# A change to a kernel

A Trainium2 kernel in raw Bass. Each change is traced through the code before it is run; then its result is given, and at the end why.

## The inputs

From the reference program:

~~~python
D_MODEL = 2048
BATCH = 1
SEQ = 256
DEPTH = 2
D_MIX = D_MODEL
D_POOL = D_MIX // 2
POOL_WINDOWS = (2, 4, 8, 16)
N_POOL_GROUPS = len(POOL_WINDOWS)
POOL_C = D_POOL // N_POOL_GROUPS
N_HEADS = 8
NOPE_DIM = 128
ROPE_DIM = 64
V_DIM = 128
D_ATT = N_HEADS * V_DIM
Q_LORA = D_MODEL // 4
KV_LORA = D_MODEL // 4
ROPE_THETA = 10000.0
Q_BLOCK = 128
D_IN = D_POOL + Q_LORA + KV_LORA + ROPE_DIM
D_FF = 5632
CONV_W = 3
PLE_DIM = 256
EPS = 1e-6
kernel_name = 'hybrid_pool_mla_convffn_ple'
_drawn_inputs = setup_inputs
def setup_inputs(seed: int = 0) -> dict:
    key = jax.random.key(seed)
    ks = jax.random.split(key, 24)
    f32 = jnp.float32
    def nrm(k, shape, fan_in):
        return jax.random.normal(k, shape, f32) * (fan_in ** -0.5)
    def gain(k, shape):
        return 1.0 + 0.02 * jax.random.normal(k, shape, f32)
    return {
        'x': jax.random.normal(ks[0], (BATCH, SEQ, D_MODEL), f32),
        'p': jax.random.normal(ks[1], (DEPTH, BATCH, SEQ, PLE_DIM), f32),
        'positions': jnp.broadcast_to(jnp.arange(SEQ, dtype=jnp.int32), (BATCH, SEQ)),
        'norm_mix_g': gain(ks[2], (DEPTH, D_MODEL)),
        'w_in': nrm(ks[3], (DEPTH, D_MODEL, D_IN), D_MODEL),
        'pool_w': nrm(ks[4], (DEPTH, N_POOL_GROUPS, POOL_C, POOL_C), POOL_C),
        'pool_scale': gain(ks[5], (DEPTH, D_POOL)),
        'q_norm_g': gain(ks[6], (DEPTH, Q_LORA)),
        'w_uq': nrm(ks[7], (DEPTH, Q_LORA, N_HEADS * (NOPE_DIM + ROPE_DIM)), Q_LORA),
        'kv_norm_g': gain(ks[8], (DEPTH, KV_LORA)),
        'w_ukv': nrm(ks[9], (DEPTH, KV_LORA, N_HEADS * (NOPE_DIM + V_DIM)), KV_LORA),
        'w_out': nrm(ks[10], (DEPTH, D_MIX, D_MODEL), D_MIX),
        'norm_ffn_g': gain(ks[11], (DEPTH, D_MODEL)),
        'w_up': nrm(ks[12], (DEPTH, D_MODEL, 2 * D_FF), D_MODEL),
        'conv_w': nrm(ks[13], (DEPTH, CONV_W, D_FF), CONV_W),
        'conv_b': 0.01 * jax.random.normal(ks[14], (DEPTH, D_FF), f32),
        'w_down': nrm(ks[15], (DEPTH, D_FF, D_MODEL), D_FF),
        'norm_ple_g': gain(ks[16], (DEPTH, D_MODEL)),
        'w_ple': nrm(ks[17], (DEPTH, PLE_DIM, D_MODEL), PLE_DIM),
        'w_ple_gate': nrm(ks[18], (DEPTH, D_MODEL, D_MODEL), D_MODEL),
        'final_norm_g': gain(ks[19], (D_MODEL,)),
    }
def setup_inputs(seed=0):
    import zlib
    import numpy as np
    out = dict(_drawn_inputs(seed))
    spreads = {}
    factors = {'norm_mix_g': 3.844,
     'pool_scale': 3.944,
     'q_norm_g': 8.0,
     'kv_norm_g': 8.0,
     'norm_ffn_g': 3.499,
     'conv_b': 8.0,
     'norm_ple_g': 8.0,
     'final_norm_g': 2.917}
    for name, (base, spread) in spreads.items():
        noise = np.random.default_rng([zlib.crc32(name.encode()), seed]).standard_normal(out[name].shape)
        drawn = base * np.exp(spread * noise) if base else spread * noise
        out[name] = __import__('jax').numpy.asarray(drawn.astype(out[name].dtype))
    for name, factor in factors.items():
        out[name] = (out[name] * factor).astype(out[name].dtype)
    return out
~~~

## The kernel

This version passes the check below. Parts that the changes do not touch are left out, as marked.

~~~python
from contextlib import ExitStack
import numpy as np
import concourse.bass as bass
from concourse import mybir
P = 128
F32 = mybir.dt.float32
F32R = mybir.dt.float32r
I32 = mybir.dt.int32
ACT = mybir.ActivationFunctionType
ALU = mybir.AluOpType
POOL_WINDOWS = (2, 4, 8, 16)
HEADS, NOPE, ROPE, VDIM = 8, 128, 64, 128
# ... lines 13 to 17 left out
RAW_SLOTS = 4
HALF_SLOTS = 6
AHEAD = 4
POOL_SETUP = 44 + 4 * len(POOL_WINDOWS) + 4 * len(POOL_WINDOWS)
DVE_REDUCED = 18
# ... lines 23 to 28 stand in the diff
    units = d_ff // BLK
    kt = d_model // P
    per_block = kt // 4
    c, chunk = 0, {}
    for name, n in (("cq", per_block), ("ckr", 6), ("pool", 2 * per_block), ("uq", 3),
                    ("ukv", 4), ("poolw", 1), ("out", n_blk * per_block), ("ffn", units * 3 * per_block),
                    ("ple", n_blk * per_block + 2)):
        chunk[name] = c
# ... lines 37 to 48 stand in the diff
    for name, n in (("cq", 1), ("pool", 2)):
        for i in range(n):
            last[block[name] + i] = 2 * (chunk[name] + (i + 1) * per_block) - 1
    last[block["ckv"]] = 2 * chunk["ckr"] + 5
    last[block["kr"]] = 2 * chunk["ckr"] + 11
    last[block["qrope"]] = 2 * chunk["uq"] + 1
    last[block["qnope"] + 1] = 2 * chunk["uq"] + 5
    last[block["knope"] + 1] = 2 * chunk["ukv"] + 3
# ... lines 57 to 63 stand in the diff
    for i in range(n_blk):
        last[block["ple"] - n_blk + i] = 2 * (chunk["ple"] - n_blk + i) + 1
    return dict(last=last, n_blk=n_blk, units=units, kt=kt, chunk=chunk, chunks=c, block=block, blocks=b, job=job, jobs=j)
def head_jobs(first):
# ... lines 68 to 79 left out
def build(nc, x, p, positions, norm_mix_g, w_in, pool_w, pool_scale, q_norm_g, w_uq, kv_norm_g, w_ukv,
          w_out, norm_ffn_g, w_up, conv_w, conv_b, w_down, norm_ple_g, w_ple, w_ple_gate, final_norm_g, out):
    L, D, _ = w_in.shape
    S = x.shape[1]
# ... lines 84 to 87 left out
    TT = S // P
    plan = layer_plan(D, D_FF)
    N_BLK, UNITS, KT = plan["n_blk"], plan["units"], plan["kt"]
    CH, BL, JB = plan["chunk"], plan["block"], plan["job"]
    CHUNKS, BLOCKS, JOBS = plan["chunks"], plan["blocks"], plan["jobs"]
    LKT = LORA // P
    PKT = D_POOL // P
    UNIT_CHUNKS = 3 * (KT // 4)
    UNIT_HALVES = 2 * UNIT_CHUNKS
    SCALE = float(NOPE + ROPE) ** -0.5
    LW = (LORA + ROPE) // 2
    KVR = LORA - LW
# ... lines 100 to 108 stand in the diff
    TAP = [POOL_S + PKT + t * FKT for t in range(3)]
    BIAS = TAP[2] + FKT
# ... lines 111 to 114 left out
    with ExitStack() as ctx:
        def sb(name, shape, dt=F32, scope=ctx):
            return scope.enter_context(nc.sbuf_tensor(name, shape, dt))
        def sem(name):
            return ctx.enter_context(nc.semaphore(name))
# ... lines 120 to 122 left out
        rstd = {n: rstds[:, i, :] for i, n in enumerate(("mix", "q", "kv", "ffn", "ple", "final"))}
        band_lo = sb("band_lo", [P, len(POOL_WINDOWS), 16], F32R)
# ... lines 125 to 131 stand in the diff
        mask = sb("mask", [P, 2 * P])
        band_hi = sb("band_hi", [P, len(POOL_WINDOWS), 3 * P], F32R)
        krt = (sb("krt_hi", [P, 2, S], F32R), sb("krt_lo", [P, 2, S], F32R))
# ... lines 135 to 156 left out
        with ExitStack() as scope:
# ... lines 158 to 168 left out
            qrt = (sb("qrt_hi", [P, HEADS // 2, S], F32R, scope=scope),
                   sb("qrt_lo", [P, HEADS // 2, S], F32R, scope=scope))
            with ExitStack() as early:
                up_ = (sb("upool_hi", [P, TT, BLK], F32R, scope=early),
                       sb("upool_lo", [P, TT, BLK], F32R, scope=early))
# ... lines 174 to 187 stand in the diff
        with ExitStack() as scope:
            fin_g = sb("fin_g", [P, D], scope=scope)
        acc = [ctx.enter_context(nc.psum_tensor(f"acc{i}", [P, 2, BLK], F32)) for i in range(2)]
        tps = ctx.enter_context(nc.psum_tensor("tps", [P, T_BANKS, BLK], F32))
# ... lines 192 to 197 left out
        w_used = sem("w_used")
        pair_ready = sem("pair_ready")
        acc_free = [sem(f"acc_free{i}") for i in range(2)]
        t_ready = sem("t_ready")
        t_done = sem("t_done")
# ... lines 203 to 219 left out
        rstd_done = sem("rstd_done")
# ... lines 221 to 230 left out
        qk_hi = sem("qk_hi")
# ... lines 232 to 234 left out
        e_done = sem("e_done")
        p_rec = sem("p_rec")
# ... lines 237 to 242 stand in the diff
        tanh_done = sem("tanh_done")
        g_done = sem("g_done")
# ... lines 245 to 254 left out
        DIFF = 2 * LKT
# ... lines 256 to 263 left out
            n = LATE[i % len(LATE)] // 2 * LW if 0 <= i < 2 * len(LATE) else HALF
            return (m % 2) * n, n
# ... lines 266 to 271 stand in the diff
            cols = slice(j * BLK, (j + 1) * BLK)
            eng.dma_start(h[:, :, cols], x.rearrange("o (t p) n -> p (o t) n", p=P)[:, :, cols]).then_inc(
# ... lines 274 to 276 left out
        def _(sp):
            def load(l, c, pieces):
                slot = c % RAW_SLOTS
                sp.wait_ge(lo_done, 2 * CHUNKS * l + 2 * c + 2)
                sp.sem_inc(slot_seen, 1)
                src, width, shape = pieces
                dst = raw[:, slot, 0:width]
                if shape is not None:
                    dst = dst.rearrange("p (a b) -> p a b", b=shape)
                sp.dma_start(dst, src).then_inc(raw_landed[slot], 16)
# ... lines 287 to 381 left out
        def _(pool):
# ... lines 383 to 436 left out
            def factor(done, src, dst, n_terms, step0, halved=False):
# ... lines 438 to 454 left out
                ins.then_inc(rstd_done, 1)
            STEPS = 4 + 2 + 2 + 4 + 5
            p_v = p.rearrange("l o (t p) n -> l p (o t) n", p=P)
            pool.sem_inc(rstd_done, 1)
            with pool.Fori(0, L) as l:
# ... lines 460 to 462 left out
                factor(5 * l + 1, sumsq_lat[:, 0, :], rstd["q"], C_LORA, STEPS * l + 4)
                pool.wait_ge(sq_lat_done, 2 * TT * l + 2 * TT)
# ... lines 465 to 471 stand in the diff
                pool.tensor_tensor(xa[1][:, 0:4, :], conv[:, :, :], xa[0][:, 0:4, :].bitcast(F32),
                                   ALU.subtract).then_inc(g_lo, 1)
# ... lines 474 to 476 left out
            pool.dma_start(fin_g[:, :], final_norm_g.rearrange("(o n) -> o n", o=1).broadcast_to([P, D])).then_inc(
# ... lines 478 to 480 left out
            pool.wait_ge(lo_done, 2 * CHUNKS * L + 2 * RAW_SLOTS)
            for t in range(TT):
                pool.tensor_tensor(h_g[:, t, :], h[:, t, 0:2 * BLK], fin_g[:, 0:2 * BLK], ALU.mult).then_inc(
                    fin_gained, 1)
            pool.wait_ge(rstd_done, 5 * L + 1)
# ... lines 486 to 503 left out
        def _(act):
# ... lines 505 to 513 left out
            def split(l, m):
                c = m // 2
                if m % (2 * CHUNKS) == 0:
                    act.wait_ge(first_landed, l * 16 + (m // (2 * CHUNKS) * 16 + 16))
# ... lines 518 to 520 left out
                act.wait_ge(w_used, l * (2 * CHUNKS) + m + 1)
                at, n = span(m)
                copy(w_hi[:, half_of(m), 0:n], raw[:, c % RAW_SLOTS, at:at + n], ACT.Copy).then_inc(hi_done, 1)
            def steps(l, a, b):
                for m in range(a, b):
# ... lines 526 to 532 stand in the diff
                ins.then_inc(done, 1)
            def mix_job(l, i):
                gained(l, JB["mix"] + i, xa, 2 * i, G_MIX + 2 * i, hT_hi)
# ... lines 536 to 545 left out
            copy(sin[:, :, :], red[:, 0], ACT.Sin).then_inc(act_setup, 1)
            copy(cos[:, :, :], red[:, 1], ACT.Sin).then_inc(act_setup, 1)
# ... lines 548 to 559 left out
            def whole(l, b, bank, dst, done):
                copy(dst, acc[b % 2][:, bank, :], ACT.Copy).then_inc(done, 1)
            with act.Fori(0, L) as l:
# ... lines 563 to 579 left out
                def latent(i):
# ... lines 581 to 587 left out
                    else:
                        for t in range(TT):
                            copy(kr_in[:, t, :], acc[b % 2][:, t, KVR:LW], ACT.Copy,
                                 scale=rstd["mix"][:, t:t + 1]).then_inc(kr_out, 1)
                        for t in range(TT):
                            copy(lat[:, i, t, LW:LORA], acc[b % 2][:, t, 0:KVR], ACT.Copy,
                                 scale=rstd["mix"][:, t:t + 1]).then_inc(acc_free[b % 2], 1)
                    for t in range(TT):
                        act.wait_ge(acc_free[b % 2], BLOCKS * l + 2 * (b // 2 + 1) + t + 1)
# ... lines 597 to 607 left out
                for t in range(TT):
                    copy(lat[:, 1, t, 0:LW], acc[b % 2][:, t, 0:LW], ACT.Copy,
                         scale=rstd["mix"][:, t:t + 1]).then_inc(acc_free[b % 2], 1)
# ... lines 611 to 617 stand in the diff
                for i in range(2):
                    gained(l, JB["ckv"] + i, xb, LAT_KV + 2 * i, G_KV + 2 * i, lat_hi)
                steps(l, 26, 28)
                def pooled(i):
                    b = BL["pool"] + i
                    block_ready(act, l, b)
                    for t in range(TT):
                        copy(up_[0][:, t, :], acc[b % 2][:, t, :], ACT.Copy,
                             scale=rstd["mix"][:, t:t + 1]).then_inc(upool_hi, 1)
# ... lines 627 to 633 stand in the diff
                pooled(0)
# ... lines 635 to 639 left out
                def qk(b, kt, number=None):
                    if number is None:
                        block_ready(act, l, b)
# ... lines 643 to 649 stand in the diff
                diffs(1)
                steps(l, 42, 44)
                qk(BL["knope"], K_T, 2)
                qk(BL["knope"] + 1, K_T + 4)
# ... lines 654 to 660 stand in the diff
                for i in range(2):
# ... lines 662 to 669 left out
                def pool_rows(n):
                    b = BL["poolw"] + n
                    block_ready(act, l, b)
                    for k in range(4):
                        kt = 4 * n + k
                        copy(xb[0][:, kt, :], acc[b % 2][:, k // 2, (k % 2) * S:(k % 2 + 1) * S], ACT.Copy,
                             scale=scalar_of(POOL_S + kt)).then_inc(ypool_hi, 1)
                for i in range(HEADS + 2):
                    if i == 0:
                        pool_rows(0)
# ... lines 680 to 689 stand in the diff
                        copy(prob[:, i % 2, 0:P], prob[:, i % 2, 0:P], ACT.Exp, bias=nmx[:, i % 2, 0:1],
                             scale=SCALE, accum_out=psums[:, i % 2, 0:1])
                        copy(prob[:, i % 2, P:3 * P], prob[:, i % 2, P:3 * P], ACT.Exp, bias=nmx[:, i % 2, 1:2],
                             scale=SCALE, accum_out=psums[:, i % 2, 1:2]).then_inc(e_done, 1)
# ... lines 694 to 715 left out
                def split_u(l, v, m):
# ... lines 717 to 720 left out
                    act.wait_ge(w_used, l * (2 * CHUNKS) + v * UNIT_HALVES + (m + 1))
                    copy(w_hi[:, half_of(m), :], raw[:, c % RAW_SLOTS, (m % 2) * HALF:(m % 2 + 1) * HALF],
                         ACT.Copy).then_inc(hi_done, 1)
                def unit(l, u, v, with_down):
                    m0 = 2 * CH["ffn"] + (16 if with_down else 0)
                    b0 = BL["ffn"] + (2 if with_down else 0)
# ... lines 727 to 755 stand in the diff
                act.wait_ge(g_done, UNITS * l + UNITS)
                copy(xa[0][:, 0:4, :], conv[:, :, :], ACT.Copy).then_inc(g_hi, 1)
                d0 = 2 * (CHUNKS - plan["n_blk"] * 4 - 2 - N_BLK)
                def ple_job(j):
# ... lines 760 to 766 stand in the diff
                e0 = d0 + 2 * N_BLK
                def pw_out(i):
                    for k in range(2):
# ... lines 770 to 774 left out
                        for t in range(TT):
                            copy(pw[:, i, t, k * BLK:(k + 1) * BLK], acc[b % 2][:, t, :], ACT.Copy).then_inc(
# ... lines 777 to 823 left out
        def _(dve):
# ... lines 825 to 870 left out
            def lo(dst, src, hi, gain=None):
                if gain is None:
                    return dve.tensor_tensor(dst, src, hi.bitcast(F32), ALU.subtract)
                return dve.scalar_tensor_tensor(dst, src, gain, hi.bitcast(F32), ALU.mult, ALU.subtract)
# ... lines 875 to 917 left out
            with dve.Fori(0, L) as l:
# ... lines 919 to 981 left out
                for t in range(TT):
# ... lines 983 to 989 left out
                    dve.tensor_tensor(tmp[0], q2, st, ALU.mult).then_inc(qr_step, 1)
                    dve.tensor_tensor(o2, q2, ct, ALU.mult)
                    dve.tensor_tensor(tmp[1], q1, st, ALU.mult).then_inc(acc_free[b % 2], 1)
                    dve.wait_ge(qr_step, 3 * TT * l + 3 * t + 1)
                    dve.tensor_tensor(o1, o1, tmp[0], ALU.subtract).then_inc(qr_step, 1)
                    dve.wait_ge(acc_free[b % 2], BLOCKS * l + 2 * (b // 2 + 1) + t + 1)
                    dve.tensor_tensor(o2, o2, tmp[1], ALU.add).then_inc(qr_step, 1)
                    dve.wait_ge(qr_step, 3 * TT * l + 3 * t + 3)
                steps(l, 38, 40)
                def qk(b, kt, number):
# ... lines 1000 to 1006 stand in the diff
                diffs(1)
# ... lines 1008 to 1011 left out
                for i in range(2):
                    job = JB["qrope"] + i
                    dve.wait_ge(qr_hi, 2 * l + i + 1)
                    two = lambda x: x[:, 2 * i:2 * i + 2, :].rearrange("p a b -> p (a b)")
                    lo(two(qrt[1]), tps[:, job % T_BANKS, :], two(qrt[0])).then_inc(t_done, 1)
                steps(l, 46, 48)
                for i in range(2):
                    b = BL["v"] + i
                    for t in range(TT):
                        dve.wait_ge(v_hi, 4 * l + 2 * i + t + 1)
                        lo(v[1][:, t, i * BLK:(i + 1) * BLK], acc[b % 2][:, t, :],
                           v[0][:, t, i * BLK:(i + 1) * BLK]).then_inc(acc_free[b % 2], 1)
                steps(l, 48, 50)
                def pool_rows(n):
                    b = BL["poolw"] + n
                    for i in range(4):
                        kt = 4 * n + i
                        if i % 2 == 0:
                            dve.wait_ge(ypool_hi, PKT * l + kt + 2)
                        ins = lo(xb[1][:, kt, :], acc[b % 2][:, i // 2, (i % 2) * S:(i % 2 + 1) * S],
                                 xb[0][:, kt, :], scalar_of(POOL_S + kt))
                        if i % 2:
                            ins.then_inc(acc_free[b % 2], 1)
                for i in range(HEADS + 2):
# ... lines 1036 to 1042 stand in the diff
                        dve.tensor_tensor_reduce(prob[:, k, P:3 * P], bank[:, P:3 * P], mask[:, :], 1.0, MASKED,
                                                 ALU.add, ALU.max, mx[:, k, 1:2]).then_inc(t_done, 1)
                        dve.wait_ge(t_done, JOBS * l + JS[i] + 1 + T_BANKS)
                        dve.tensor_scalar(nmx[:, k, :], mx[:, k, :], -SCALE, None, ALU.mult).then_inc(s_ready, 1)
# ... lines 1047 to 1050 left out
                    if i >= 2:
                        dve.wait_ge(y_hi, HEADS * l + i - 1)
                        lo(xb[1][:, PKT + i - 2, :], tps[:, JY[i - 2] % T_BANKS, 0:S],
                           xb[0][:, PKT + i - 2, :]).then_inc(t_done, 1)
                    if 1 <= i <= HEADS:
                        dve.wait_ge(pt_hi, HEADS * l + i)
                        lo(pt[1][:, :], tps[:, JT[i - 1] % T_BANKS, 0:3 * P], pt[0][:, :]).then_inc(t_done, 1)
# ... lines 1058 to 1069 left out
                def add_block(l, b, j, v, finished):
                    block_ready(dve, l, b, v)
                    for t in range(TT):
                        hb = h[:, t, j * BLK:(j + 1) * BLK]
                        dve.tensor_tensor(hb, acc[b % 2][:, t, :], hb, ALU.add).then_inc(acc_free[b % 2], 1)
                    if finished:
                        dve.wait_ge(acc_free[b % 2], BLOCKS * l + 2 * (b // 2 + 2))
                        dve.sem_inc(h_ready, 1)
# ... lines 1078 to 1093 left out
                add_block(l, BL["out"] + 3, 3, None, True)
                steps(l, 84, 86)
                out_job(3)
# ... lines 1097 to 1160 stand in the diff
                with dve.Fori(1, UNITS) as u:
                    unit(l, u, u - 1, True)
                d0 = 2 * (CHUNKS - 4 * N_BLK - 2 - N_BLK)
                e0 = d0 + 2 * N_BLK
                bd = BL["ple"] - N_BLK
                def ple_job(j):
                    for i in (2 * j, 2 * j + 1):
                        gained(l, JB["ple_norm"] + i, xb, 2 * i, G_PLE + 2 * i, hT_hi, 3 * HJ * l + 2 * HJ + i + 1)
# ... lines 1169 to 1175 stand in the diff
                    steps(l, d0 + 2 + 2 * j, d0 + 3 + 2 * j)
                    ple_job(j)
                    steps(l, d0 + 3 + 2 * j, d0 + 4 + 2 * j)
                def gate(j):
                    b = BL["ple"] + 2 + j + 2 * (j // 2)
                    if j < N_BLK - 1:
                        dve.wait_ge(acc_free[b % 2], BLOCKS * l + 2 * (b // 2 + 2))
                    if j % 2 == 0:
                        bp = BL["ple"] + 4 * (j // 2) + 1
                        dve.wait_ge(acc_free[bp % 2], BLOCKS * l + 2 * (bp // 2 + 2))
# ... lines 1186 to 1190 left out
                    def added(t):
                        hb = h[:, t, j * BLK:(j + 1) * BLK]
# ... lines 1193 to 1230 left out
        def _(pe):
# ... lines 1232 to 1239 left out
            def three(dst, a_hi, a_lo, b_hi, b_lo, first, last):
                pe.matmul(dst, a_hi, b_hi, start=first, stop=False)
                pe.matmul(dst, a_lo, b_hi, start=False, stop=False)
                return pe.matmul(dst, a_hi, b_lo, start=False, stop=last)
            def halves(l, m, v=None):
                base = l * (2 * CHUNKS) + (2 * RAW_SLOTS + m + 1) if v is None else \
                    l * (2 * CHUNKS) + v * UNIT_HALVES + (2 * RAW_SLOTS + m + 1)
                pe.wait_ge(lo_done, base)
                return w_hi[:, half_of(m), :], w_lo[:, half_of(m), :]
            def free_acc(l, b, v=None):
# ... lines 1250 to 1256 stand in the diff
                    free_acc(l, b, v)
                for k in range(2):
                    cols = slice(k * BLK, (k + 1) * BLK)
                    for t in range(TT):
                        tok = slice(t * P, (t + 1) * P)
                        ins = three(acc[b % 2][:, t, :], x[0][:, kt + k, tok], x[1][:, kt + k, tok], hi[:, cols],
                                    lo[:, cols], first and k == 0, last and k == 1)
                ins.then_inc(w_used, 1)
            def square_halves(l, m, b, x, a, z, v=None):
# ... lines 1266 to 1272 stand in the diff
            def block_split(l, b, v=None):
# ... lines 1274 to 1280 stand in the diff
                    for i in range(2):
                        ins = pe.transpose(bank[:, i * S + t * P:i * S + (t + 1) * P], tiles(t, i), ident[:, :])
                ins.then_inc(t_ready, 1)
# ... lines 1284 to 1295 left out
            with pe.Fori(0, L) as l:
# ... lines 1297 to 1497 left out
                square_halves(l, m_out, b_out + 3, xb, 0, 2)
                pe.wait_ge(h_ready, 3 * N_BLK * l + N_BLK + 3)
# ... lines 1500 to 1548 stand in the diff
                    unit(u, u - 1, True)
                m, b = 2 * (CH["ple"] - N_BLK), BL["ple"] - N_BLK
                pe.wait_ge(g_lo, UNITS * l + UNITS)
# ... lines 1552 to 1560 left out
                def last_rows(m, b):
                    for t in range(TT):
                        tok = slice(t * P, (t + 1) * P)
                        for i in range(5, KT // 2):
                            hi, lo = halves(l, m + i)
                            for k in range(2):
                                cols = slice(k * BLK, (k + 1) * BLK)
# ... lines 1568 to 1628 left out
~~~

## The check

Each version is built for the chip and then run in the instruction-level simulator with its race detector on. The run must end, and the outputs must be finite and agree with the reference within bounds. A version can fail by a data race, a semaphore race, a deadlock, NaN or inf, wrong values, a read of memory that it has not written, or a refusal by the build. The simulator fills memory that was never written with NaN and refuses most reads of bytes that still belong to an earlier tile.

## Change 1, to the kernel above

~~~diff
--- before.py
+++ after.py
@@ -23,6 +23,10 @@
 BLK = 512
 LATE = (6, 6, 4)
 T_BANKS = 4
+ACC_UNIT = 4
+JOB_UNIT = 8
+ROWS_JOBS = 5
+P_JOBS = 4
 WARM = 20
 def layer_plan(d_model, d_ff):
     n_blk = d_model // BLK
@@ -37,12 +41,14 @@
         c += n
     b, block = 0, {}
     for name, n in (("cq", 1), ("ckv", 1), ("kr", 1), ("pool", 2), ("qrope", 1), ("qnope", 2), ("knope", 2),
-                    ("v", 2), ("poolw", 2), ("out", n_blk), ("ffn", units * (2 + n_blk)), ("ple", 2 * n_blk)):
+                    ("v", 2), ("poolw", 2), ("out", n_blk), ("ffn", 2 + ACC_UNIT * (units - 1) + n_blk),
+                    ("ple", 2 * n_blk)):
         block[name] = b
         b += n
     j, job = 0, {}
     for name, n in (("mix", kt // 2), ("cq", 2), ("kr", 1), ("ckv", 2), ("diff", 4), ("qrope", 2),
-                    ("heads", 3 * HEADS), ("ffn_norm", kt // 2), ("ffn", 4 * units), ("p", 1), ("ple_norm", kt // 2)):
+                    ("heads", 3 * HEADS), ("ffn_norm", kt // 2), ("rows", ROWS_JOBS), ("ffn", 4 + JOB_UNIT * (units - 1)),
+                    ("p", P_JOBS), ("ple_norm", kt // 2)):
         job[name] = j
         j += n
     last = {}
@@ -57,7 +63,7 @@
     last[block["v"] + 1] = 2 * chunk["ukv"] + 7
     for i in range(2):
         last[block["poolw"] + i] = 2 * chunk["poolw"] + i
-    for name, ends in (("out", (11, 15, 23, 31)), ("ffn", (7, 15, 23, 31, 33, 35, 37, 39)),
+    for name, ends in (("out", (11, 15, 23, 31)), ("ffn", (7, 7, 23, 23, 33, 35)),
                        ("ple", (1, 1, 9, 17, 19, 19, 27, 35))):
         for i, m in enumerate(ends):
             last[block[name] + i] = 2 * chunk[name] + m
@@ -100,9 +106,17 @@
     assert 3 * LW <= HALF and sum(LATE) == KT
     assert TT == 2 and LORA == BLK and D_POOL == 2 * BLK and PLE == 2 * P and LKT == 4
     assert CHUNKS % RAW_SLOTS == 0 and 2 * CHUNKS % HALF_SLOTS == 0 and UNIT_CHUNKS % RAW_SLOTS == 0
-    assert BLOCKS % 2 == 0 and JOBS % T_BANKS == 0
+    assert BLOCKS % 2 == 0 and JOBS % T_BANKS == 0 and JB["ffn"] % T_BANKS == 0 and BL["ffn"] % 2 == 0
     JS, JT, JY = head_jobs(JB["heads"])
     LAST = plan["last"]
+    FFN_JOBS = JB["p"] - JB["ffn"]
+    TURNS = JOBS - (ROWS_JOBS - 1) - FFN_JOBS - (P_JOBS - 1)
+    def turned(l, job):
+        n = job
+        for name, skipped in (("rows", ROWS_JOBS - 1), ("ffn", FFN_JOBS), ("p", P_JOBS - 1)):
+            if job > JB[name]:
+                n -= skipped
+        return TURNS * l + (n + 1)
     G_MIX, G_FFN, G_PLE = 0, KT, 2 * KT
     POOL_S = 3 * KT
     FKT = D_FF // P
@@ -125,7 +139,8 @@
         raw = sb("raw", [P, RAW_SLOTS, CHUNK])
         w_hi = sb("w_hi", [P, HALF_SLOTS, HALF], F32R)
         w_lo = sb("w_lo", [P, HALF_SLOTS, HALF], F32R)
-        xa = (sb("xa_hi", [P, KT, S], F32R), sb("xa_lo", [P, KT, S], F32R))
+        x_both = sb("xa", [P, KT, 2, S], F32R)
+        xa = (x_both[:, :, 0, :], x_both[:, :, 1, :])
         xb = (sb("xb_hi", [P, KT, S], F32R), sb("xb_lo", [P, KT, S], F32R))
         h = sb("h", [P, TT, D])
         ident = sb("ident", [P, P])
@@ -174,14 +189,14 @@
             prob = sb("prob", [P, 2, 3 * P], scope=scope)
             pt = (sb("pt_hi", [P, 3 * P], F32R, scope=scope), sb("pt_lo", [P, 3 * P], F32R, scope=scope))
         with ExitStack() as scope:
-            gate_tok = sb("gate_tok", [P, TT, BLK], scope=scope)
-            up_tok = sb("up_tok", [P, TT, BLK], scope=scope)
+            gate_f = sb("gate_f", [P, 4, S], scope=scope)
+            up_f = sb("up_f", [P, 4, S], scope=scope)
             conv = sb("conv", [P, 4, S], scope=scope)
-            sig = sb("sig", [P, 4, S], scope=scope)
             gt = (sb("gt_hi", [P, 4, S], F32R, scope=scope), sb("gt_lo", [P, 4, S], F32R, scope=scope))
             p_tok = sb("p_tok", [P, TT, PLE], scope=scope)
             ppt = (sb("ppt_hi", [P, 2, S], F32R, scope=scope), sb("ppt_lo", [P, 2, S], F32R, scope=scope))
             sq_h = sb("sq_h", [P, TT, BLK], mybir.dt.bfloat16, scope=scope)
+            rstd_row = sb("rstd_row", [P, S], scope=scope)
         with ExitStack() as scope:
             pw = sb("pw", [P, 2, TT, 2 * BLK], scope=scope)
             sg = sb("sg", [P, 2, TT, BLK], scope=scope)
@@ -237,6 +252,12 @@
         p_norm = sem("p_norm")
         pt_hi = sem("pt_hi")
         y_hi = sem("y_hi")
+        rows_wide = sem("rows_wide")
+        rows_done = sem("rows_done")
+        gate_step = sem("gate_step")
+        up_done = sem("up_done")
+        gate_lo = sem("gate_lo")
+        up_lo = sem("up_lo")
         conv_step = sem("conv_step")
         silu_done = sem("silu_done")
         conv_done = sem("conv_done")
@@ -266,6 +287,9 @@
         def block_ready(eng, l, b, v=None):
             base = l * (2 * CHUNKS) if v is None else l * (2 * CHUNKS) + v * UNIT_HALVES
             eng.wait_ge(w_used, base + (HALF_SLOTS + LAST[b] + 1))
+        def halves_used(eng, l, m, v=None):
+            base = l * (2 * CHUNKS) if v is None else l * (2 * CHUNKS) + v * UNIT_HALVES
+            eng.wait_ge(w_used, base + (HALF_SLOTS + m + 1))
         def scalar_of(col):
             return prm[:, col:col + 1]
         def load_x(eng, j):
@@ -465,7 +489,7 @@
                 factor(5 * l + 2, sumsq_lat[:, 1, :], rstd["kv"], C_LORA, STEPS * l + 6)
                 pool.wait_ge(sq_done, TT * (3 * N_BLK * l + SQ + N_BLK + 2))
                 factor(5 * l + 3, sumsq[:, :, :], rstd["ffn"], C_D, STEPS * l + 8)
-                pool.wait_ge(t_ready, JOBS * l + JB["ffn"] + 1)
+                block_ready(pool, l, BL["ffn"])
                 pool.dma_start(p_tok[:, :, :], p_v[bass.ds(l, 1)].rearrange("l p t n -> p (l t) n")).then_inc(
                     p_landed, 16)
                 pool.wait_ge(g_hi, UNITS * l + UNITS)
@@ -526,7 +550,7 @@
                     split(l, m + AHEAD)
             act.sem_inc(sq_done, TT)
             def gained(l, job, dst, kt, gain, done):
-                act.wait_ge(t_ready, JOBS * l + job + 1)
+                act.wait_ge(t_ready, turned(l, job))
                 for i in range(2):
                     ins = copy(dst[0][:, kt + i, :], tps[:, job % T_BANKS, i * S:(i + 1) * S], ACT.Copy,
                                scale=scalar_of(gain + i))
@@ -611,7 +635,7 @@
                 steps(l, 14, 20)
                 latent(1)
                 steps(l, 20, 26)
-                act.wait_ge(t_ready, JOBS * l + JB["kr"] + 1)
+                act.wait_ge(t_ready, turned(l, JB["kr"]))
                 bank = tps[:, JB["kr"] % T_BANKS, 0:S]
                 copy(krt[0][0:ROPE, 0, :], bank[0:ROPE], ACT.Copy)
                 copy(krt[0][ROPE:P, 1, :], bank[ROPE:P], ACT.Copy).then_inc(kr_hi, 1)
@@ -627,7 +651,7 @@
                 def diffs(i):
                     for k in range(2):
                         job = JB["diff"] + 2 * i + k
-                        act.wait_ge(t_ready, JOBS * l + job + 1)
+                        act.wait_ge(t_ready, turned(l, job))
                         kt = DIFF + 4 * i + 2 * k
                         copy(xb[0][:, kt:kt + 2, :].rearrange("p a b -> p (a b)"), tps[:, job % T_BANKS, :],
                              ACT.Copy).then_inc(diff_hi, 1)
@@ -643,7 +667,8 @@
                     else:
                         act.wait_ge(pair_ready, 5 * l + number)
                     for k in range(2):
-                        whole(l, b, k, xa[0][:, kt + 2 * k:kt + 2 * k + 2, :].rearrange("p a b -> p (a b)"), qk_hi)
+                        copy(xa[0][:, kt + 2 * k:kt + 2 * k + 2, :], acc[b % 2][:, k, :].rearrange(
+                            "p (a b) -> p a b", b=S), ACT.Copy).then_inc(qk_hi, 1)
                 qk(BL["qnope"], Q_T, 1)
                 qk(BL["qnope"] + 1, Q_T + 4)
                 steps(l, 40, 42)
@@ -654,7 +679,7 @@
                 steps(l, 44, 46)
                 for i in range(2):
                     job = JB["qrope"] + i
-                    act.wait_ge(t_ready, JOBS * l + job + 1)
+                    act.wait_ge(t_ready, turned(l, job))
                     copy(qrt[0][:, 2 * i:2 * i + 2, :].rearrange("p a b -> p (a b)"), tps[:, job % T_BANKS, :],
                          ACT.Copy).then_inc(qr_hi, 1)
                 steps(l, 46, 48)
@@ -680,10 +705,10 @@
                     if i == HEADS + 1:
                         steps(l, 49 + i, 50 + i)
                     if i >= 2:
-                        act.wait_ge(t_ready, JOBS * l + JY[i - 2] + 1)
+                        act.wait_ge(t_ready, turned(l, JY[i - 2]))
                         copy(xb[0][:, PKT + i - 2, :], tps[:, JY[i - 2] % T_BANKS, 0:S], ACT.Copy).then_inc(y_hi, 1)
                     if 1 <= i <= HEADS:
-                        act.wait_ge(t_ready, JOBS * l + JT[i - 1] + 1)
+                        act.wait_ge(t_ready, turned(l, JT[i - 1]))
                         copy(pt[0][:, :], tps[:, JT[i - 1] % T_BANKS, 0:3 * P], ACT.Copy).then_inc(pt_hi, 1)
                     if i < HEADS:
                         act.wait_ge(s_ready, HEADS * l + i + 1)
@@ -727,29 +752,24 @@
                     def go(a, b):
                         for m in range(a, b):
                             split_u(l, v, m0 + m + AHEAD)
-                    def at_block(k):
-                        block_ready(act, l, b0 + k, v)
-                    def rows_out(k, dst):
-                        at_block(k)
-                        for t in range(TT):
-                            copy(dst[:, t, :], acc[(b0 + k) % 2][:, t, :], ACT.Copy,
-                                 scale=rstd["ffn"][:, t:t + 1]).then_inc(acc_free[(b0 + k) % 2], 1)
                     if with_down:
                         go(0, 2)
-                        at_block(-1)
+                        halves_used(act, l, m0 - 1, v)
                         act.wait_ge(g_done, UNITS * l + u)
                         copy(gt[0][:, :, :], conv[:, :, :], ACT.Copy).then_inc(g_hi, 1)
-                    go(2, 8)
-                    if not with_down:
-                        act.wait_ge(rstd_done, 5 * l + 5)
-                    rows_out(0, gate_tok)
-                    go(8, 13)
+                    go(2, 9)
+                    for k in range(2):
+                        block_ready(act, l, b0 + k, v)
+                        copy(gate_f[:, 2 * k:2 * k + 2, :], acc[k][:, :, S:2 * S], ACT.Copy).then_inc(gate_lo, 1)
+                    go(9, 13)
                     act.wait_ge(conv_done, UNITS * l + u + 1)
-                    copy(sig[:, :, :], conv[:, :, :], ACT.Tanh, scale=0.5).then_inc(tanh_done, 1)
-                    go(13, 16)
-                    rows_out(1, up_tok)
+                    copy(gate_f[:, :, :], conv[:, :, :], ACT.Tanh, scale=0.5).then_inc(tanh_done, 1)
+                    go(13, 17 if with_down else 16)
+                    halves_used(act, l, m0 + 15, v)
+                    act.wait_ge(g_done, UNITS * l + u)
+                    copy(up_f[:, :, :], tps[:, :, S:2 * S], ACT.Copy).then_inc(up_lo, 1)
                     if with_down:
-                        go(16, 24)
+                        go(17, 24)
                 unit(l, 0, 0, False)
                 with act.Fori(1, UNITS) as u:
                     unit(l, u, u - 1, True)
@@ -760,7 +780,7 @@
                     for i in (2 * j, 2 * j + 1):
                         norm_job(JB["ple_norm"], i, xb, G_PLE)
                 steps(l, d0, d0 + 1)
-                act.wait_ge(t_ready, JOBS * l + JB["p"] + 1)
+                act.wait_ge(t_ready, turned(l, JB["p"]))
                 copy(ppt[0][:, :, :].rearrange("p a b -> p (a b)"), tps[:, JB["p"] % T_BANKS, :], ACT.Copy).then_inc(
                     p_hi, 1)
                 steps(l, d0 + 1, d0 + 3)
@@ -1000,7 +1020,9 @@
                     for k in range(2):
                         dve.wait_ge(qk_hi, 8 * l + number + k + 1)
                         two = lambda x: x[:, kt + 2 * k:kt + 2 * k + 2, :].rearrange("p a b -> p (a b)")
-                        lo(two(xa[1]), acc[b % 2][:, k, :], two(xa[0])).then_inc(acc_free[b % 2], 1)
+                        lo(xa[1][:, kt + 2 * k:kt + 2 * k + 2, :], acc[b % 2][:, k, :].rearrange(
+                            "p (a b) -> p a b", b=S), xa[0][:, kt + 2 * k:kt + 2 * k + 2, :]).then_inc(
+                                acc_free[b % 2], 1)
                 qk(BL["qnope"], Q_T, 0)
                 qk(BL["qnope"] + 1, Q_T + 4, 2)
                 steps(l, 40, 42)
@@ -1036,7 +1058,7 @@
                     k = i % 2
                     if i < HEADS:
                         bank = tps[:, JS[i] % T_BANKS]
-                        dve.wait_ge(t_ready, JOBS * l + JS[i] + 1)
+                        dve.wait_ge(t_ready, turned(l, JS[i]))
                         dve.sem_inc(scores_seen, 1)
                         dve.tensor_tensor_reduce(prob[:, k, 0:P], bank[:, 0:P], mask[:, P:2 * P], 1.0, MASKED,
                                                  ALU.add, ALU.max, mx[:, k, 0:1])
@@ -1097,64 +1119,96 @@
                 def unit(l, u, vv, with_down):
                     m0 = 2 * CH["ffn"] + (16 if with_down else 0)
                     b0 = BL["ffn"] + (2 if with_down else 0)
-                    j0 = JB["ffn"] + (4 if with_down else 0)
                     c0 = 8 * UNITS * l + 8 * u
                     def go(a, b):
                         for m in range(a, b):
                             split(l, m0 + m + AHEAD, vv)
-                    def job_ready(k):
-                        dve.wait_ge(t_ready, JOBS * l + 4 * vv + (j0 + k + 1))
                     def tap(t, ft):
                         return prm[:, bass.ds(4 * u + (TAP[t] + ft), 1)]
-                    def gate_t(ft):
-                        return tps[:, (j0 + ft // 2) % T_BANKS, (ft % 2) * S:(ft % 2 + 1) * S]
+                    def rows_spread():
+                        dve.wait_ge(rstd_done, 5 * l + 5)
+                        for t in range(TT):
+                            ins = dve.tensor_scalar(up_f[:, t, 0:P], ident[:, :], 0.0, rstd["ffn"][:, t:t + 1],
+                                                    ALU.mult, ALU.add)
+                        ins.then_inc(rows_wide, 1)
+                    def rows_kept():
+                        dve.wait_ge(t_ready, turned(l, JB["rows"]))
+                        dve.tensor_copy(rstd_row[:, :], tps[:, JB["rows"] % T_BANKS, 0:S]).then_inc(t_done, ROWS_JOBS)
+                        dve.wait_ge(t_done, JOBS * l + (JB["ffn"] + T_BANKS))
+                        dve.sem_inc(rows_done, 1)
+                    def by_row(x):
+                        return x, rstd_row[:, :].unsqueeze(1).broadcast_to([P, 4, S])
                     if with_down:
                         go(0, 2)
                         dve.wait_ge(g_hi, UNITS * l + u)
                         lo(gt[1][:, :, :], conv[:, :, :], gt[0][:, :, :]).then_inc(g_lo, 1)
-                    go(2, 11)
+                        go(2, 9)
+                    else:
+                        go(2, 4)
+                        rows_spread()
+                        go(4, 8)
+                        rows_kept()
+                        go(8, 9)
+                        dve.wait_ge(rows_done, l + 1)
+                    for k in range(2):
+                        dve.wait_ge(gate_lo, 2 * UNITS * l + 2 * u + (k + 1))
+                        dve.tensor_tensor(gate_f[:, 2 * k:2 * k + 2, :], acc[k][:, :, 0:S], gate_f[:, 2 * k:2 * k + 2, :],
+                                          ALU.add).then_inc(gate_step, 1)
+                        dve.wait_ge(gate_step, 3 * UNITS * l + 3 * u + (k + 1))
+                        dve.sem_inc(acc_free[k], 2)
+                    go(9, 10)
+                    dve.tensor_tensor(gate_f[:, :, :], *by_row(gate_f[:, :, :]), ALU.mult).then_inc(gate_step, 1)
+                    go(10, 11)
+                    dve.wait_ge(gate_step, 3 * UNITS * l + 3 * u + 3)
                     for ft in range(4):
-                        if ft % 2 == 0:
-                            job_ready(ft // 2)
-                        dve.tensor_scalar(conv[:, ft, :], gate_t(ft), tap(2, ft),
+                        dve.tensor_scalar(conv[:, ft, :], gate_f[:, ft, :], tap(2, ft),
                                           prm[:, bass.ds(4 * u + (BIAS + ft), 1)], ALU.mult,
                                           ALU.add).then_inc(conv_step, 1)
+                    go(11, 12)
                     for ft in range(4):
                         dve.wait_ge(conv_step, c0 + (ft + 1))
-                        dve.scalar_tensor_tensor(conv[:, ft, 1:S], gate_t(ft)[:, 0:S - 1], tap(1, ft), conv[:, ft, 1:S],
+                        dve.scalar_tensor_tensor(conv[:, ft, 1:S], gate_f[:, ft, 0:S - 1], tap(1, ft), conv[:, ft, 1:S],
                                                  ALU.mult, ALU.add).then_inc(conv_step, 1)
+                    go(12, 13)
                     for ft in range(4):
                         dve.wait_ge(conv_step, c0 + (4 + ft + 1))
-                        ins = dve.scalar_tensor_tensor(conv[:, ft, 2:S], gate_t(ft)[:, 0:S - 2], tap(0, ft),
+                        ins = dve.scalar_tensor_tensor(conv[:, ft, 2:S], gate_f[:, ft, 0:S - 2], tap(0, ft),
                                                        conv[:, ft, 2:S], ALU.mult, ALU.add)
-                        if ft % 2:
-                            ins.then_inc(t_done, 1)
-                    dve.wait_ge(t_done, JOBS * l + 4 * vv + (j0 + 2 + T_BANKS))
-                    dve.sem_inc(conv_done, 1)
-                    go(11, 14)
+                    ins.then_inc(conv_done, 1)
+                    go(13, 15)
                     dve.wait_ge(tanh_done, UNITS * l + u + 1)
-                    dve.scalar_tensor_tensor(conv[:, :, :], sig[:, :, :], 1.0, conv[:, :, :], ALU.add,
+                    dve.scalar_tensor_tensor(conv[:, :, :], gate_f[:, :, :], 1.0, conv[:, :, :], ALU.add,
                                              ALU.mult).then_inc(silu_done, 1)
-                    go(14, 16)
+                    go(15, 16)
+                    dve.wait_ge(silu_done, 2 * UNITS * l + 2 * u + 1)
+                    dve.tensor_tensor(conv[:, :, :], *by_row(conv[:, :, :]), ALU.mult).then_inc(silu_done, 1)
                     def gated():
-                        dve.wait_ge(silu_done, UNITS * l + u + 1)
-                        for k in range(2):
-                            job_ready(2 + k)
-                            two = conv[:, 2 * k:2 * k + 2, :].rearrange("p a b -> p (a b)")
-                            dve.scalar_tensor_tensor(two, tps[:, (j0 + 2 + k) % T_BANKS, :], 0.5, two, ALU.mult,
-                                                     ALU.mult).then_inc(t_done, 1)
-                        dve.wait_ge(t_done, JOBS * l + 4 * vv + (j0 + 4 + T_BANKS))
-                        dve.sem_inc(g_done, 1)
+                        dve.wait_ge(up_lo, UNITS * l + u + 1)
+                        dve.tensor_tensor(up_f[:, :, :], tps[:, :, 0:S], up_f[:, :, :], ALU.add).then_inc(up_done, 1)
+                        dve.wait_ge(up_done, UNITS * l + u + 1)
+                        dve.sem_inc(t_done, 4)
+                        dve.wait_ge(silu_done, 2 * UNITS * l + 2 * u + 2)
+                        dve.scalar_tensor_tensor(conv[:, :, :], up_f[:, :, :], 0.5, conv[:, :, :], ALU.mult,
+                                                 ALU.mult).then_inc(g_done, 1)
+                    def add_down(j):
+                        if j < 2:
+                            add_block(l, b0 + 2 + j, j, vv, False)
+                            return
+                        halves_used(dve, l, m0 + 17 + 2 * j, vv)
+                        for t in range(TT):
+                            hb = h[:, t, j * BLK:(j + 1) * BLK]
+                            dve.tensor_tensor(hb, tps[:, 2 * (j - 2) + t, :], hb, ALU.add).then_inc(t_done, 1)
                     if with_down:
-                        go(16, 19)
-                        add_block(l, b0 + 2, 0, vv, False)
+                        go(16, 17)
                         gated()
+                        go(17, 19)
+                        add_down(0)
                         go(19, 21)
-                        add_block(l, b0 + 3, 1, vv, False)
+                        add_down(1)
                         go(21, 23)
-                        add_block(l, b0 + 4, 2, vv, False)
+                        add_down(2)
                         go(23, 24)
-                        add_block(l, b0 + 5, 3, vv, False)
+                        add_down(3)
                     else:
                         gated()
                 unit(l, 0, 0, False)
@@ -1169,7 +1223,7 @@
                 steps(l, d0, d0 + 1)
                 dve.wait_ge(p_hi, l + 1)
                 two = lambda x: x[:, :, :].rearrange("p a b -> p (a b)")
-                lo(two(ppt[1]), tps[:, JB["p"] % T_BANKS, :], two(ppt[0])).then_inc(t_done, 1)
+                lo(two(ppt[1]), tps[:, JB["p"] % T_BANKS, :], two(ppt[0])).then_inc(t_done, P_JOBS)
                 steps(l, d0 + 1, d0 + 2)
                 for j in range(N_BLK):
                     add_block(l, bd + j, j, None, True)
@@ -1250,7 +1304,7 @@
                 if v is None:
                     pe.wait_ge(acc_free[b % 2], BLOCKS * l + 2 * (b // 2 + 1))
                 else:
-                    pe.wait_ge(acc_free[b % 2], BLOCKS * l + (2 + N_BLK) * v + 2 * (b // 2 + 1))
+                    pe.wait_ge(acc_free[b % 2], BLOCKS * l + ACC_UNIT * v + 2 * (b // 2 + 1))
             def square_half(l, m, b, x, kt, first, last, v=None):
                 hi, lo = halves(l, m, v)
                 if first:
@@ -1266,7 +1320,7 @@
                 for i in range(a, z):
                     square_half(l, m + i, b, x, 2 * i, i == 0, i == KT // 2 - 1, v)
             def new_job(l, job, v=None):
-                pe.wait_ge(t_done, JOBS * l + (job + 1) if v is None else JOBS * l + 4 * v + (job + 1))
+                pe.wait_ge(t_done, JOBS * l + (job + 1) if v is None else JOBS * l + JOB_UNIT * v + (job + 1))
                 return tps[:, job % T_BANKS]
             def jobs_split(l, job):
                 pe.wait_ge(t_done, JOBS * l + (job + 1 + T_BANKS))
@@ -1274,7 +1328,7 @@
                 if v is None:
                     pe.wait_ge(acc_free[b % 2], BLOCKS * l + 2 * (b // 2 + 2))
                 else:
-                    pe.wait_ge(acc_free[b % 2], BLOCKS * l + (2 + N_BLK) * v + 2 * (b // 2 + 2))
+                    pe.wait_ge(acc_free[b % 2], BLOCKS * l + ACC_UNIT * v + 2 * (b // 2 + 2))
             def turn(l, job, tiles, v=None):
                 bank = new_job(l, job, v)
                 for t in range(TT):
@@ -1500,49 +1554,79 @@
                 turn_h(l, JB["ffn_norm"], 4)
                 turn_h(l, JB["ffn_norm"], 5)
                 square_halves(l, m_out, b_out + 3, xb, 2, 8)
-                def down(m, b, g, v=None):
+                def down(m, b, g, v=None, job=None):
                     for i in range(2):
                         hi, lo = halves(l, m + i, v)
-                        if i == 0:
+                        if i == 0 and job is None:
                             free_acc(l, b, v)
                         for k in range(2):
                             cols = slice(k * BLK, (k + 1) * BLK)
                             for t in range(TT):
                                 tok = slice(t * P, (t + 1) * P)
                                 ft = 2 * i + k
-                                ins = three(acc[b % 2][:, t, :], g[0][:, ft, tok], g[1][:, ft, tok], hi[:, cols],
+                                if job is None:
+                                    dst = acc[b % 2][:, t, :]
+                                elif ft == 0:
+                                    dst = new_job(l, job + t, v)
+                                else:
+                                    dst = tps[:, (job + t) % T_BANKS]
+                                ins = three(dst, g[0][:, ft, tok], g[1][:, ft, tok], hi[:, cols],
                                             lo[:, cols], ft == 0, ft == 3)
                         ins.then_inc(w_used, 1)
                         yield i
+                def by_rows(m, bank, a, z, v):
+                    for i in range(a, z):
+                        hi, lo = halves(l, m + i, v)
+                        for n in range(4):
+                            dst = bank(n, i == 0)
+                            for k in range(2):
+                                kt = 2 * i + k
+                                cols = slice(k * BLK + n * P, k * BLK + (n + 1) * P)
+                                def wide(first, last):
+                                    return pe.matmul(dst, hi[:, cols], x_both[:, kt, :, :].rearrange("p a s -> p (a s)"),
+                                                     start=first, stop=last)
+                                def half():
+                                    return pe.matmul(dst[:, S:2 * S], lo[:, cols], xa[0][:, kt, :], start=False,
+                                                     stop=False)
+                                if kt < KT - 1:
+                                    wide(kt == 0, False)
+                                    ins = half()
+                                else:
+                                    half()
+                                    ins = wide(False, True)
+                        ins.then_inc(w_used, 1)
                 def unit(u, v, with_down):
                     m0 = 2 * CH["ffn"] + (16 if with_down else 0)
                     b0 = BL["ffn"] + (2 if with_down else 0)
                     j0 = JB["ffn"] + (4 if with_down else 0)
-                    def turn_rows(rows, b, k):
-                        block_split(l, b, v)
-                        for i in range(2):
-                            turn(l, j0 + k + i, lambda t, n: rows[:, t, (2 * i + n) * P:(2 * i + n + 1) * P], v)
+                    def gate_bank(n, first):
+                        if first and n % 2 == 0:
+                            free_acc(l, b0 + n // 2, v)
+                        return acc[n // 2][:, n % 2, :]
+                    def up_bank(n, first):
+                        return new_job(l, j0 + n, v) if first else tps[:, n]
                     if with_down:
-                        square_halves(l, m0, b0, xa, 0, 8, v)
+                        by_rows(m0, gate_bank, 0, 8, v)
                     else:
-                        square_halves(l, m0, b0, xa, 0, 2, v)
+                        by_rows(m0, gate_bank, 0, 2, v)
                         pe.wait_ge(h_ready, 3 * N_BLK * l + N_BLK + 4)
                         turn_h(l, JB["ffn_norm"], 6)
                         turn_h(l, JB["ffn_norm"], 7)
-                        square_halves(l, m0, b0, xa, 2, 6, v)
+                        by_rows(m0, gate_bank, 2, 6, v)
+                        pe.wait_ge(rows_wide, l + 1)
+                        bank = new_job(l, JB["rows"])
+                        for t in range(TT):
+                            ins = pe.transpose(bank[:, t * P:(t + 1) * P], up_f[:, t, 0:P], ident[:, :])
+                        ins.then_inc(t_ready, 1)
                         jobs_split(l, JB["ffn_norm"] + 7)
-                        square_halves(l, m0, b0, xa, 6, 8, v)
-                    square_halves(l, m0 + 8, b0 + 1, xa, 0, 3, v)
-                    turn_rows(gate_tok, b0, 0)
-                    square_halves(l, m0 + 8, b0 + 1, xa, 3, 8, v)
+                        by_rows(m0, gate_bank, 6, 8, v)
+                    by_rows(m0 + 8, up_bank, 0, 8, v)
                     if with_down:
                         pe.wait_ge(g_lo, UNITS * l + u)
                         for j in range(N_BLK):
-                            for i in down(m0 + 16 + 2 * j, b0 + 2 + j, gt, v):
-                                if j == 1 and i == 0:
-                                    turn_rows(up_tok, b0 + 1, 2)
-                    else:
-                        turn_rows(up_tok, b0 + 1, 2)
+                            for _ in down(m0 + 16 + 2 * j, b0 + 2 + j, gt, v,
+                                          None if j < 2 else j0 + 4 + 2 * (j - 2)):
+                                pass
                 jobs_split(l, JB["ffn_norm"] + 5)
                 unit(0, 0, False)
                 with pe.Fori(1, UNITS) as u:
~~~

### Trace

1. The diff in order.
- Constants, `layer_plan`: FFN blocks become 2+4·10+4, new "rows" jobs 5, "ffn" jobs 4+8·10, "p" jobs 4; `LAST` for ffn changes.
- `turned` gives new `t_ready` counts.
- `xa` becomes two views of `x_both [P,KT,2,S]`.
- FFN scope: `gate_f`, `up_f` replace `gate_tok`, `up_tok`; `sig` goes; `rstd_row` is added at the end.
- New semaphores; helper `halves_used`; the pool's `p_tok` wait becomes `block_ready`.
- ACT, DVE: `t_ready` waits use `turned`; `qk` uses 3-D views; `unit` is rewritten.
- PE: `by_rows` into `acc` and all four `tps` banks, a rows transpose, down blocks 2 and 3 in `tps`.

2. Plan by hand. Blocks before ffn: 1+1+1+2+1+2+2+2+2+4 = 18, even. ffn takes 46, so ple starts at 64 and BLOCKS = 72. Jobs: mix 0, cq 8, kr 10, ckv 11, diff 13, qrope 17, heads 19, ffn_norm 43, rows 51, ffn 56, p 140, ple_norm 144, JOBS = 152. 56 % 4 = 0 and 152 % 4 = 0, so the asserts hold.

3. `t_ready`. TURNS = 152−4−84−3 = 61, and the posts are 51+1+1+8 = 61. `turned(0, rows)` = 52, `turned(0, p)` = 140−88+1 = 53, `turned(0, 144)` = 54. These are the actual post numbers.

4. `t_done`. `new_job` needs job+1, so the start value is 4. After job 50 it is 55; `rows_kept` adds 5, giving 60 = `JB["ffn"] + T_BANKS`. Unit 0 up waits 57..60, and `sem_inc(t_done, 4)` gives 64. Unit 1 (v=0) up waits 61..64, then 68. Down jobs 64..67 wait 65..68, which the value 64 cannot meet, so PE overwrites no up bank before DVE has consumed it. Their adds give 72. With v=1, up waits 69..72. At v=9 the end is 144; p waits 141, adds 4 to 148; ple_norm waits 145. All line up, and the increments shown are from one engine in order.

5. `acc_free`. For block 18, acc0 needs 2·10 = 20, which is 2 plus nine even blocks. `sem_inc(acc_free[k], 2)` gives 22, and block 20 needs 22. Each looped unit adds 4 per acc, matching `ACC_UNIT * v`. Final down block 60 needs 62 = 2+30·2. Closed.

6. `by_rows`. Is the accumulation sound? For each bank the first matmul is `wide(True, ...)` over 512 fp32, a full bank, so `first_mm` clears once. Columns 0:S collect hi·hi and S:2S collect hi·lo plus lo·hi. The Trainium skill limits a matmul output to one 2 KiB bank; 512 fp32 fits. The last kt ends with `wide(False, True)`. Correct.

7. Could ACT or DVE read a bank that PE writes? `block_ready` for both gate blocks waits half 7 (or 23), the last gate half. `halves_used(m0 + 15)` covers up. ACT reads the S:2S parts, and DVE follows `gate_lo` or `up_lo`. PE's next write to those banks waits for `acc_free` or `t_done`. Ordered.

8. Rows. `up_f[:, t, 0:P]` = ident·0 + rstd per partition; its transpose puts rstd of token p in column p on every partition. `rows_wide` precedes the transposes. `rstd_row` is read after the `t_done` wait for 60. PE reaches the job after halves 0..5, whose lo parts come before `rows_spread`, so no cycle shows. ACT overwrites `up_f` only after half 15, past the transposes.

9. DVE chain. `gate_step` posts 3 per unit, waits +1, +2, +3. `conv_step` posts 8 per unit, waits up to 8. `silu_done` posts 2, waits +1, +2. `conv_done` sits on the last tap, in a strict FIFO engine. Tanh overwrites `gate_f` only after it. The next unit's ACT write of `gate_f` follows its `g_done` wait. The product is (tanh+1)·conv·rstd·0.5·up with un-normalised up. Right.

10. The FFN scope's byte layout changed; which later scopes share it? The scopes open one after another at the same base, with `pw`, `sg` directly after the FFN scope. Per partition:
- before: gate_tok 0, up_tok 4096, conv 8192, sig 12288, gt 16384..24576, p_tok 24576..26624, ppt_hi 26624..28672, ppt_lo to 30720, sq_h after;
- after: gate_f 0, up_f 4096, conv 8192..12288, gt 12288..20480, p_tok 20480..22528, ppt_hi 22528..24576, ppt_lo 24576..26624, sq_h 26624..28672.
- PLE scope: pw [2,2,1024] fp32 is 16384 bytes, 0..16384; sg [2,2,512] fp32 is 8192 bytes, 16384..24576.
Before, `ppt` lay wholly above `sg`. Now `ppt_hi` occupies exactly `sg[:, 1, 1, :]`.

11. Are `ppt_hi` and `sg` live together? The ple ends are (1,1,9,17,19,19,27,35): blocks +0,+1 are the first w_ple product (halves 0,1), +2,+3 are gates 0 and 1 (halves to 9 and 17), +4,+5 the second w_ple product (halves 18,19), +6,+7 gates 2 and 3. `gate(j)` confirms it with `b = BL["ple"] + 2 + j + 2 * (j // 2)`. `ppt` is written once per layer, from job p, before all of this, so halves 18 and 19 read it again.

12. Could that second read come before `sg` slot 1 is written? Block +5 uses acc1, which gate 1 (block +3) holds; PE must wait until gate 1's acc is freed. The line that evacuates the gate is left out; `sg` has two slots of TT × BLK, the shape of one gate block each, so gates 0 and 1 evidently fill slots 0 and 1. That write has then replaced `ppt_hi` before PE's reads of halves 18 and 19 for acc1, and nothing printed rewrites `ppt`.

13. Consequence. The second product, feeding output columns 1024..2047, multiplies w_ple by gate values in place of p's high part. Those are finite, so no NaN follows. Is it also a race? Write and read are linked through the freed acc when both accs must be free before half 18; an unseen line decides the first block's free wait, so a race stays possible but secondary. The first product, at halves 0 and 1, precedes every gate and is intact.

14. Remaining places. `p_tok` at 20480 overlaps `sg[:, 1, 0, :]`, but is dead once transposed, and its next load waits for the next layer's gate halves. `sq_h` starts at 26624, above `sg`. Total space shrinks by 3072 bytes in this scope. The 3-D `qk` views match the strided `xa`; the left-out uses of `xa` cannot be checked.

15. Weighing. The counters, banks and arithmetic of the new unit close. The shifted layout puts `ppt_hi` under `sg`'s second slot while `ppt` is still needed, on every schedule. The forecast is finite but wrong outputs, with a reported race or stale-owner read as the lesser possibilities.

Verdict before the run: it gives wrong values (chance of passing: 12 in 100).

### Result

The version failed with a data race.

~~~text
RaceCondition: Single-core race (core 0)
WRITE(sg) without proper synchronization with prior op READ(ppt_hi) which is PE instruction #5629, but this WRITE is only synchronized with PE instructions through #5626.
Prior Instruction I-7787 :  PE Matmult out=[dt.float32@acc0_set:[[1024, 128], [1, 512]]] in=[dt.float32r@w_lo_set:[[6144, 128], [1, 512]], dt.float32r@ppt_hi_set:[[512, 128], [1, 128]]] start_tensor_calc=False stop_tensor_calc=False tile_size=(128, 128) tile_position=(0, 0) 
Current Instruction I-2492 : ACT Activation out=[dt.float32@sg_set+1536:[[2048, 128], [1, 512]]] in=[dt.float32@acc1_set+512:[[1024, 128], [1, 512]], 0, dt.float32@rstds_set+9:[[12, 128], [1, 1]], 0] func=ActivationFunctionType.Tanh  update:S[acc_free1]++1
~~~

## Trying a fix

Steps 10 to 12 found the overlap. `sg_set+1536` is byte 16384 + 6144 = 22528, where `ppt_hi` starts. The colliding access is narrower than step 12 expected: the Tanh into `sg` knows PE #5626, while #5629, a second-product `acc0` matmul, still reads `ppt_hi`. `sig`'s lost 4096 bytes must be reserved.

~~~diff
--- before.py
+++ after.py
@@ -193,9 +193,10 @@
             up_f = sb("up_f", [P, 4, S], scope=scope)
             conv = sb("conv", [P, 4, S], scope=scope)
+            rstd_rows = sb("rstd_rows", [P, 4, S], scope=scope)
+            rstd_row = rstd_rows[:, 0, :]
             gt = (sb("gt_hi", [P, 4, S], F32R, scope=scope), sb("gt_lo", [P, 4, S], F32R, scope=scope))
             p_tok = sb("p_tok", [P, TT, PLE], scope=scope)
             ppt = (sb("ppt_hi", [P, 2, S], F32R, scope=scope), sb("ppt_lo", [P, 2, S], F32R, scope=scope))
             sq_h = sb("sq_h", [P, TT, BLK], mybir.dt.bfloat16, scope=scope)
-            rstd_row = sb("rstd_row", [P, S], scope=scope)
         with ExitStack() as scope:
             pw = sb("pw", [P, 2, TT, 2 * BLK], scope=scope)
~~~

`rstd_rows` takes `sig`'s old bytes 12288 to 16384, so `p_tok`, `ppt` and `sq_h` return to their old offsets and the scope ends at 32768 again. `rstd_row` now lies under `pw`, but its last read precedes the final `g_done`, for which ACT waits before the PLE stage. The next write is DVE's, a layer later. The main risk is a second fault at the layer boundary or in final values, which the early stop hid. Chance of passing: 82 in 100.

The patched version passed the check.

The run confirms that `ppt_hi` clear of `sg` removes the race and that outputs agree; the patched version was not run on a chip. The patch cures the fault without added waits and gives up the 3072 bytes saved, now the last three rows of `rstd_rows`, which no line reads or writes. "`sig`'s lost 4096 bytes must be reserved" is too strong: 2048 bytes below `ppt_hi` would lift it to 24576, where `sg` ends. Placing #5629 in the second product rests on left-out PE lines.

## Why change 1 failed

A write needs synchronization with every earlier read of the same bytes by another engine; the message reports such a pair. Before the change, `sig` held the 4096 bytes that kept `ppt` above the end of `sg`, so gate 1's Tanh and the reads of p's high part never met. A chip would be harmed too: the Trainium skill's architecture overview says that engines run independently and that unsynced access to the same memory is a real hazard.

The trace in hindsight. Steps 10 and 11 found the overlap and the second reading of `ppt`. Step 12 stopped short: it followed block +5 in `acc1` and treated the order found there as deciding the case. Block +4 uses `acc0`, and `pe.wait_ge(acc_free[b % 2], ...)` in `free_acc` waits for one accumulator. Gate 1 frees `acc1`, so the printed helper gives block +4's reads no tie to gate 1's Tanh. `block_ready` for gate 1's block covers PE up to gate 1's last half, before those reads. The ACT lines that would call it are left out, but the message shows that the Tanh's synchronization with PE ends before #5629.

Step 13 called the race possible but secondary, and step 15 ranked wrong values above a reported race. Block +5's reads, for output columns 1536..2047, follow the overwrite. For columns 1024..1535 the first reads depend on timing, and the PE loop that would settle the later ones is left out. Step 13's range of 1024..2047 was therefore wider than the printed lines support. The detector's report came first.

The `p_tok` overlap noted in step 14 is also absent from the patched version. The job, block and byte counts in steps 2 to 5 and 10 recount correctly.

To carry over. When a change adds, removes, resizes or reorders tensors in a scope whose bytes a later scope reuses, recompute every start address and find the survivors still used there. For each such use, check whether any wait, its own bank's or another, orders it with the new write, before ruling out a race.
